# A change to a kernel

A Trainium2 kernel in Tile. Each change is traced through the code before it is run; then its result is given, and at the end why.

## The inputs

From the reference program:

~~~python
D_MODEL = 1024
BATCH = 1
SEQ = 2048
DEPTH = 1
DEC_BATCH = 8
DEC_SEQ = 1
PAST_LEN = 16384
PAGE_SIZE = 128
H_A = 4
DK = D_MODEL // 8
DV = D_MODEL // 8
QK_DIM = H_A * DK
V_DIM = H_A * DV
QKV_DIM = 2 * QK_DIM + V_DIM
CONV_A = 4
DELTA_CHUNK = 64
H_B = 4
D_B = D_MODEL // 8
SGU_DIM = H_B * D_B
SGU_CHUNK = 128
OFF_Z = QKV_DIM
OFF_BETA = OFF_Z + V_DIM
OFF_ALPHA = OFF_BETA + H_A
OFF_U = OFF_ALPHA + H_A
OFF_VB = OFF_U + SGU_DIM
IN_DIM = OFF_VB + SGU_DIM
MIX_DIM = V_DIM + SGU_DIM
D_FF = ((8 * D_MODEL // 3 + 127) // 128) * 128
CONV_F = 3
N_MOD = 6
EPS = 1e-6
kernel_name = "hymba_gdn_chunkmlp_convffn_adaln_step"
_first_inputs = setup_inputs
_narrow_inputs = setup_inputs
~~~

The reference program's inputs, by name, type and shape:

~~~text
x_prompt: float32 [1, 2048, 1024]
x_sample: float32 [8, 1, 1024]
state_delta: float32 [1, 8, 4, 128, 128]
state_qkv_conv: float32 [1, 8, 3, 1536]
state_ffn_conv: float32 [1, 8, 2, 5632]
c_prompt: float32 [1, 1024]
c_sample: float32 [8, 1024]
w_mod: float32 [1, 1024, 6144]
b_mod: float32 [1, 6144]
norm1: float32 [1, 1024]
w_in: float32 [1, 1024, 3080]
conv_qkv: float32 [1, 4, 1536]
a_log: float32 [1, 4]
dt_bias: float32 [1, 4]
gdn_norm: float32 [1, 128]
sgu_norm: float32 [1, 4, 128]
w_sgu: float32 [1, 4, 128, 128]
b_sgu: float32 [1, 4, 128]
w_out: float32 [1, 1024, 1024]
norm2: float32 [1, 1024]
w_up: float32 [1, 1024, 5632]
conv_ffn_w: float32 [1, 3, 5632]
conv_ffn_b: float32 [1, 5632]
w_down: float32 [1, 2816, 1024]
final_norm: float32 [1024]
~~~

## The kernel

This version passes the check below. Parts that the changes do not touch are left out, as marked.

~~~python
from contextlib import ExitStack
from itertools import chain
import numpy as np
import concourse.bass as bass
import concourse.tile as tile
from concourse import mybir
F32 = mybir.dt.float32
F32R = mybir.dt.float32r
BF16 = mybir.dt.bfloat16
AF = mybir.ActivationFunctionType
ALU = mybir.AluOpType
PSUM = bass.MemoryType.PSUM
DRAM = bass.MemoryType.DRAM
D = 1024
KT = 8
NS = 8
T = 2048
COLS = NS + T
NSEG = 4
SEG = 512
DFF = 2816
FT = 22
EPS = 1e-6
BIG = 1e30
HW = NS + T // 2
VEC = {}
_o = 0
for _n, _w in (("norm1", 8), ("norm2", 8), ("final", 8), ("b_mod", 48), ("cqkv", 48),
               ("cffn", 132), ("cffb", 44), ("gdn", 1), ("sgun", 4)):
    VEC[_n] = (_o, _w)
    _o += _w
NVEC = _o
NROW = 4 + 4 + 512 + 4
def trunk(ctx, tc, A, O):
    nc = tc.nc
    V, S_, G, PE = nc.vector, nc.scalar, nc.gpsimd, nc.tensor
    def pool(stack, name, bufs=1, **kw):
        return stack.enter_context(tc.tile_pool(name=name, bufs=bufs, **kw))
    con = pool(ctx, "con")
    dr = pool(ctx, "dr", space=DRAM)
    pg = pool(ctx, "pg", bufs=3, space=PSUM)
# ... lines 42 to 44 left out
    def psg():
        return pg.tile([128, 512], F32, tag="g", name="g")
    def pst():
        return pt.tile([128, 512], F32, tag="t", name="t")
    def psc():
        return pc.tile([128, 512], F32, tag="c", name="c")
    ident = con.tile([128, 128], F32, name="ident")
    upper = con.tile([128, 128], F32, name="upper")
    ones = con.tile([128, 128], F32, name="ones")
    vec = con.tile([128, NVEC], F32, name="vec")
    mod = con.tile([128, 48, 9], F32, name="mod")
    s1 = con.tile([128, 8, 9], F32, name="s1")
    s2 = con.tile([128, 8, 9], F32, name="s2")
    epst = con.tile([128, 1], F32, name="epst")
    halo = con.tile([128, 12, 3], F32, name="halo")
    halof = con.tile([128, 44, 2], F32, name="halof")
    nc.scalar.dma_start(out=vec, in_=A["vec"])
    nc.scalar.dma_start(out=ident, in_=A["ident"])
    nc.scalar.dma_start(out=upper, in_=A["upper"])
    V.memset(ones, 1.0)
    V.memset(epst, EPS)
    G.memset(halo, 0.0)
    G.memset(halof, 0.0)
    def vc(name, i=0, n=1):
        o, _ = VEC[name]
        return vec[:, o + i:o + i + n]
    x1d = [[dr.tile([128, HW], F32, name=f"x1d{i}_{k}") for k in range(KT)] for i in range(2)]
    h2d = [[dr.tile([128, HW], F32, name=f"h2d{i}_{k}") for k in range(KT)] for i in range(2)]
    def sub_lo(out, a, hi, eng=None):
        (eng or V).tensor_tensor(out=out, in0=a, in1=hi.bitcast(F32), op=ALU.subtract)
    def split(out_h, out_l, a, eng=None):
        S_.activation(out=out_h, in_=a, func=AF.Copy)
        sub_lo(out_l, a, out_h, eng)
    def blocks(W):
        n = -(-W // 512)
        return [(i * (W // n), W // n) for i in range(n)]
    def gemm_steps(ps, w, mov, c0, n, order=None):
        ks = order or range(len(mov))
        for k in ks:
            wh, wl = w[k]
            mh, ml = mov[k]
            PE.matmul(ps[:, :n], wh, mh[:, c0:c0 + n], start=k == ks[0], stop=False)
            PE.matmul(ps[:, :n], wh, ml[:, c0:c0 + n], start=False, stop=False)
            PE.matmul(ps[:, :n], wl, mh[:, c0:c0 + n], start=False, stop=k == ks[-1])
            yield 3 * n / 2400
    def run(steps):
        for _ in steps:
            pass
    def gemm(*a):
        run(gemm_steps(*a))
    def weave(main, side):
        now = ready = 0.0
        with tc.manual_schedule(engines={mybir.EngineType.PE}):
            for dt in main:
                now += dt
                while side and ready <= now:
                    step = next(side, None)
                    if step is None:
                        side = None
                    else:
                        now += step[0]
                        ready = now + step[1]
            if side:
                run(side)
    wp = pool(ctx, "wp")
    v4 = lambda a: a.rearrange("p (t i) -> p t i", t=4)
    def wslab(src):
        raw = wp.tile([128, 1024], F32, tag="wr", name="wr", bufs=2)
        nc.sync.dma_start(out=raw, in_=src)
        return raw
    def weight(src, p=wp, t=""):
        raw = wslab(src)
        wh = p.tile([128, 1024], F32R, tag="wh" + t, name="wh", bufs=2)
        wl = p.tile([128, 1024], F32R, tag="wl" + t, name="wl", bufs=2)
        split(wh, wl, raw)
        return [(wh[:, k * 128:(k + 1) * 128], wl[:, k * 128:(k + 1) * 128]) for k in range(KT)]
    def rstd_of(out, ps, n, width):
        S_.activation(out=out[:, :n], in_=ps[:, :n], func=AF.Sqrt, scale=1.0 / width,
                      bias=epst[0:out.shape[0], 0:1])
        V.reciprocal(out=out[:, :n], in_=out[:, :n])
    def token_rstd(pl, bank, acc, n, c):
        m = n // c
        ps = bank()
        for i in range(m):
            PE.matmul(ps[0:c, i:i + 1], acc[:, i * c:i * c + c], ones[:, 0:1], start=True, stop=True)
        r = pl.tile([128, 4], F32, tag="rtok", name="rtok", bufs=2)
        rstd_of(r[0:c], ps[0:c], m, D)
        ps = bank()
        for i in range(m):
            PE.matmul(ps[:, i * c:i * c + c], r[0:c, i:i + 1].to_broadcast([c, 128]), ident[0:c, 0:c],
                      start=True, stop=True)
        return ps
    st1 = ExitStack()
    stp = ExitStack()
    p1 = pool(stp, "p1", side="right", reuse_waits="tile")
    hp = pool(st1, "hp", bufs=8, reuse_waits="tile")
    pa = pool(st1, "pa", reuse_waits="tile")
    mp = pool(st1, "mp", bufs=8, reuse_waits="tile")
    def small(shape, tag, bufs=2):
        return p1.tile(list(shape), F32, tag=tag, name=tag, bufs=bufs)
    def nm():
        return p1.tile([128, 520], F32, tag="nm", name="nm", bufs=3)
    def cv():
        return p1.tile([128, 520], F32, tag="cv", name="cv", bufs=4)
    def lt():
        return pa.tile([128, 512], F32, tag="lt", name="lt", bufs=3)
    def sv(shape=(128, 1024)):
        return pa.tile(list(shape), F32, tag="sv", name="sv", bufs=3)
    def uvt():
        return p1.tile([128, 2, 520], F32, tag="uv", name="uv", bufs=2)
    def big(pl, tag, shape=(128, 16, 128)):
        return pl.tile(list(shape), F32, tag=tag, name=tag)
    wsT = p1.tile([128, 4, 128], F32, name="wsT")
    rows = p1.tile([128, NROW], F32, name="rows")
    maskneg = p1.tile([128, 128], F32, name="maskneg")
    nega = p1.tile([128, 4], F32, name="nega")
    wbah = p1.tile([128, 240], F32R, name="wbah")
    cact = p1.tile([128, 8, 32], F32, name="cact")
    raws = p1.tile([128, 12, 8], F32, name="raws")
    zs = p1.tile([128, 4, 8], F32, name="zs")
    us = p1.tile([128, 4, 8], F32, name="us")
    gvs = p1.tile([128, 4, 8], F32, name="gvs")
    dt_b, alog, bsg = rows[:, 0:4], rows[:, 4:8], rows[:, 8:520].rearrange("p (h i) -> p h i", h=4)
    w00 = rows[:, 520:524]
    nd = dr.tile([4, 16, 32, 32], F32, name="nd")
    td = dr.tile([4, 16, 32, 32], F32, name="td")
    def mod_group(b, slabs):
        ps = pm.tile([128, 512], F32, tag="m", name="m")
        for n in range(16):
            i2, k = divmod(n, KT)
            i = 0
            while i < 4:
                wm = next(slabs)
                w = min(wm.shape[1], 1024 - i * 256)
                c = b * 2048 + i2 * 1024 + i * 256
                nc.sync.dma_start(out=wm[:, 0:w], in_=A["w_mod"][k * 128:(k + 1) * 128, c:c + w])
                for j in range(w // 256):
                    PE.matmul(ps[32 * i:32 * i + 32, i2 * 256:i2 * 256 + 256], cact[:, k, :],
                              wm[:, j * 256:(j + 1) * 256], start=k == 0, stop=k == KT - 1,
                              tile_position=(0, 32 * i))
                    i += 1
            yield
        m = nm()
        S_.activation(out=m[:, 0:512], in_=ps, func=AF.Copy)
        tp = pst()
        for j in range(4):
            PE.transpose(tp[:, j * 128:(j + 1) * 128], m[:, j * 128:(j + 1) * 128], ident)
        for j in range(4):
            f0 = b * 16 + (j // 2) * 8 + j % 2
            V.tensor_tensor(out=mod[:, f0:f0 + 7:2, :],
                            in0=tp[:, j * 128:(j + 1) * 128].rearrange("p (i c) -> p i c", i=4)[:, :, 0:9],
                            in1=vc("b_mod", f0, 7)[:, 0:7:2].unsqueeze(2).to_broadcast([128, 4, 9]), op=ALU.add)
        yield
    def mp_slabs():
        while True:
            for tag in ("mh", "ml"):
                yield mp.tile([128, 520], F32, tag=tag, name="slab")[:, 0:512]
    def scale_of(out, sc, nrm):
        V.scalar_tensor_tensor(out=out, in0=mod[:, sc:sc + 8, :], scalar=1.0,
                               in1=vc(nrm, 0, 8).unsqueeze(2).to_broadcast([128, 8, 9]),
                               op0=ALU.add, op1=ALU.mult)
    def load_x(s):
        c0 = 0 if s == 0 else NS + SEG * s
        W = SEG + (NS if s == 0 else 0)
        x = []
        for k in range(0, KT, 2):
            t = pa.tile([128, 2, 520], F32, tag="kqx", name="x", bufs=4)
            nc.sync.dma_start(out=t[:, :, :W], in_=A["xT"][k * 128:(k + 2) * 128, c0:c0 + W].rearrange(
                "(k p) w -> p k w", p=128))
            x += [t[:, 0], t[:, 1]]
        return c0, W, x
    def norm_sum(x, W):
        acc = nm()
        for k in range(KT):
            if k == 0:
                S_.activation(out=acc[:, :W], in_=x[k][:, :W], func=AF.Square)
            else:
                sq = nm()
                S_.activation(out=sq[:, :W], in_=x[k][:, :W], func=AF.Square)
                G.tensor_tensor(out=acc[:, :W], in0=acc[:, :W], in1=sq[:, :W], op=ALU.add)
        rstd = nm()
        for c0, n in blocks(W):
            ps = token_rstd(p1, psc, acc[:, c0:c0 + n], n, 65 if n == 260 else 128)
            S_.activation(out=rstd[:, c0:c0 + n], in_=ps[:, :n], func=AF.Copy)
        return rstd
    def qkv_tile(ft, h, W, out=None):
        w = weight(A["w_in"][ft])
        off = W - SEG
        cr = cv()
        V.tensor_copy(out=cr[:, 0:3], in_=halo[:, ft, :])
        acc = cv()
        for c0, n in blocks(W):
            ps = psg()
            gemm(ps, w, h, c0, n)
            o = off if c0 == 0 else 0
            if o:
                V.tensor_copy(out=raws[:, ft, :], in_=ps[:, 0:o])
            d0 = c0 + o - off
            S_.activation(out=cr[:, 3 + d0:3 + d0 + n - o], in_=ps[:, o:n], func=AF.Copy)
            S_.activation(out=acc[:, d0:d0 + n - o], in_=ps[:, o:n], func=AF.Copy, scale=vc("cqkv", ft * 4 + 3))
        V.tensor_copy(out=halo[:, ft, :], in_=cr[:, SEG:SEG + 3])
        acc = acc[:, 0:SEG]
        for j in (2, 1, 0):
            V.scalar_tensor_tensor(out=acc, in0=cr[:, j:j + SEG], scalar=vc("cqkv", ft * 4 + j),
                                   in1=acc, op0=ALU.mult, op1=ALU.add)
        acc = v4(acc)
        out = acc if out is None else out
        S_.activation(out=out, in_=acc, func=AF.Silu)
        return out
    def ba_tile(s, h, W):
        off = W - SEG
        nt = 5 if s == 0 else 4
        raw = nm()
        for b0, n in blocks(W):
            ps = psg()
            for k in range(KT):
                for i in range(2):
                    PE.matmul(ps[:, :n], wbah[:, k * 16:k * 16 + 128], h[k][i][:, b0:b0 + n],
                              start=k == 0 and i == 0, stop=k == KT - 1 and i == 1)
            S_.activation(out=raw[0:32, b0:b0 + n], in_=ps[0:32, :n], func=AF.Copy)
        ps = pst()
        for t in range(nt):
            c = off + 128 * t if t < 4 else 0
            PE.transpose(ps[:, t * 32:t * 32 + 32], raw[0:32, c:c + 128], ident[0:32, 0:32])
        ba = small((128, 5, 16), "ba")
        V.tensor_copy(out=ba[:, :nt], in_=ps[:, :nt * 32].rearrange("p (t c) -> p t c", c=32)[:, :, 0:16])
        bt = ba.rearrange("p t c -> p c t")[:, :, 0:nt]
        beta, g, x, e = (small((128, 4, 5), n) for n in ("beta", "g", "gx", "ge"))
        N = slice(0, nt)
        bc = lambda a: a.unsqueeze(2).to_broadcast([128, 4, nt])
        V.tensor_tensor(out=beta[:, :, N], in0=bt[:, 0:4], in1=bt[:, 8:12], op=ALU.add)
        V.tensor_tensor(out=x[:, :, N], in0=bt[:, 4:8], in1=bt[:, 12:16], op=ALU.add)
        V.tensor_tensor(out=x[:, :, N], in0=x[:, :, N], in1=bc(dt_b), op=ALU.add)
        V.scalar_tensor_tensor(out=e[:, :, N], in0=x[:, :, N], scalar=-1.0, in1=x[:, :, N],
                               op0=ALU.mult, op1=ALU.max)
        S_.activation(out=e[:, :, N], in_=e[:, :, N], func=AF.Exp, scale=-1.0)
        S_.activation(out=beta[:, :, N], in_=beta[:, :, N], func=AF.Exp, scale=-1.0)
        S_.activation(out=e[:, :, N], in_=e[:, :, N], func=AF.Ln, bias=ones[:, 0:1])
        V.scalar_tensor_tensor(out=g[:, :, N], in0=x[:, :, N], scalar=0.0, in1=e[:, :, N],
                               op0=ALU.max, op1=ALU.add)
        V.tensor_tensor(out=g[:, :, N], in0=g[:, :, N], in1=bc(nega), op=ALU.mult)
        V.tensor_scalar(out=beta[:, :, N], in0=beta[:, :, N], scalar1=1.0, scalar2=None, op0=ALU.add)
        V.reciprocal(out=beta[:, :, N], in_=beta[:, :, N])
        ps = psc()
        PE.matmul(ps[:, 0:16], upper, g[:, :, 0:4], start=True, stop=True)
        PE.matmul(ps[:, 16:32], ones, g[:, :, 0:4], start=True, stop=True)
        gc = small((128, 32), "gc")
        V.tensor_copy(out=gc, in_=ps[:, 0:32])
        ed = small((128, 32), "ed")
        V.tensor_tensor(out=ed[:, 0:16], in0=gc[:, 16:32], in1=gc[:, 0:16], op=ALU.subtract)
        V.tensor_copy(out=ed[:, 16:32], in_=gc[:, 16:32])
        S_.activation(out=ed, in_=ed, func=AF.Exp)
        return beta, g, gc, ed
    def square_sum(src, out, tag):
        junk = p1.tile([128, 128], BF16, tag="jk" + tag, name="jk")
        S_.activation(out=junk, in_=src, func=AF.Square, accum_out=out)
    def k_head(hd, Z):
        kq, gc, ed, beta = Z["kq"][hd], Z["gc"], Z["ed"], Z["beta"]
        gb = psc()
        for t in range(4):
            u = hd * 4 + t
            PE.matmul(gb[:, t * 128:(t + 1) * 128], gc[:, u:u + 1].to_broadcast([128, 128]), ident,
                      start=True, stop=True)
        dm = Z["A"][:, hd * 4:hd * 4 + 4, :]
        for t in range(4):
# ... lines 310 to 312 left out
        S_.activation(out=dm, in_=dm, func=AF.Exp)
        S_.activation(out=Z["eg"][:, hd], in_=v4(gb), func=AF.Exp)
# ... lines 315 to 321 left out
        cd = Z["cd"][:, hd * 4:hd * 4 + 4]
        V.tensor_scalar(out=c, in0=sk, scalar1=EPS, scalar2=None, op0=ALU.add)
        V.reciprocal(out=c, in_=c)
        V.tensor_tensor(out=c, in0=c, in1=beta[:, hd, 0:4], op=ALU.mult)
        V.tensor_tensor(out=cd, in0=c, in1=ed[:, hd * 4:hd * 4 + 4], op=ALU.mult)
        for t in range(4):
            S_.activation(out=Z["ktok"][:, t, hd, :], in_=tk[:, t * 128:(t + 1) * 128], func=AF.Copy,
                          scale=cd[:, t:t + 1])
        gr = psc()
        for t in range(4):
            PE.matmul(gr[:, t * 128:(t + 1) * 128], kq[:, t, 0, :], kq[:, t, 0, :], start=True, stop=True)
        for t in range(4):
            V.scalar_tensor_tensor(out=Z["N"][:, hd * 4 + t, :], in0=gr[:, t * 128:(t + 1) * 128],
                                   scalar=c[:, t:t + 1], in1=dm[:, t, :], op0=ALU.mult, op1=ALU.mult)
    def q_head(hd, Z):
# ... lines 337 to 340 left out
        for t in range(4):
            square_sum(tq[:, t * 128:(t + 1) * 128], Z["ssq"][:, 1, hd * 4 + t:hd * 4 + t + 1], "q")
        gr = psc()
        for t in range(4):
            PE.matmul(gr[:, t * 128:(t + 1) * 128], kq[:, t, 0, :], kq[:, t, 1, :], start=True, stop=True)
        for t in range(4):
            u = hd * 4 + t
# ... lines 348 to 352 left out
    def v_head(hd, vf, Z):
        tv = pst()
        for t in range(4):
            PE.transpose(tv[:, t * 128:(t + 1) * 128], vf[:, t, :], ident)
        for t in range(4):
            S_.activation(out=Z["vtok"][:, t, hd, :], in_=tv[:, t * 128:(t + 1) * 128], func=AF.Copy,
                          scale=Z["rt"][:, hd * 4 + t:hd * 4 + t + 1])
    def solve_load(Z):
        for b in range(4):
            nc.scalar.dma_start(out=nd[b].rearrange("u j i -> j u i"),
                                in_=Z["N"][32 * b:32 * b + 32, :, 32 * b:32 * b + 32])
        NB, TB = sv((64, 32, 32)), sv((64, 32, 32))
        nc.scalar.dma_start(out=NB, in_=nd.rearrange("b u j i -> (b u) j i"))
        G.memset(TB, 0.0)
        G.memset(TB.rearrange("p i c -> p (i c)")[:, 0:1024:33], 1.0)
        Z["NB"], Z["TB"], Z["TP"] = NB, TB, pa.tile([64, 256], F32, tag="TP", name="TP")
    def solve_steps(Z, js):
        NB, TB, TP = Z["NB"], Z["TB"], Z["TP"]
        for j in js:
            r, w = 31 - j, j + 1
            tmp = TP[:, 0:r * w].rearrange("p (i c) -> p i c", i=r)
            V.tensor_tensor(out=tmp, in0=NB[:, j, j + 1:32].unsqueeze(2).to_broadcast([64, r, w]),
                            in1=TB[:, j:j + 1, 0:w].to_broadcast([64, r, w]), op=ALU.mult)
            V.tensor_tensor(out=TB[:, j + 1:32, 0:w], in0=TB[:, j + 1:32, 0:w], in1=tmp, op=ALU.subtract)
    def solve_merge(Z):
        N, TT = Z["N"], Z["TT"]
        u32 = lambda a: a.rearrange("p (u c) -> p u c", u=16)
        nc.scalar.dma_start(out=td.rearrange("b u i c -> (b u) i c"), in_=Z["TB"])
        Tn = lt()
# ... lines 382 to 384 left out
        V.transpose(out=tr, in_=Tn)
# ... lines 386 to 388 left out
        TA = sv((128, 16, 64))
        V.memset(TA[0:32, :, 32:64], 0.0)
        for b in range(2):
            V.tensor_copy(out=TA[32 * b:32 * b + 32, :, 32 * b:32 * b + 32], in_=Tn[32 * b:32 * b + 32])
        px = psc()
        for u in range(16):
            for b1 in (0, 2):
                r1, r2 = 32 * b1, 32 * b1 + 32
                PE.matmul(px[r2:r2 + 32, u * 32:u * 32 + 32], N[r1:r1 + 32, u, r2:r2 + 32], Tn[r1:r1 + 32, u, :],
                          start=True, stop=True, tile_position=(r1, r2))
        Xs = u32(lt())
        for b1 in (0, 2):
            r2 = 32 * b1 + 32
            V.tensor_copy(out=Xs[r2:r2 + 32], in_=u32(px)[r2:r2 + 32])
        py = psc()
        for u in range(16):
            for b1 in (0, 2):
                r1, r2 = 32 * b1, 32 * b1 + 32
                PE.matmul(py[r1:r1 + 32, u * 32:u * 32 + 32], Xs[r2:r2 + 32, u, :], TT[r2:r2 + 32, u, r2:r2 + 32],
                          start=True, stop=True, tile_position=(r2, r1))
            PE.matmul(py[32:64, u * 32:u * 32 + 32], TT[32:64, u, 32:64], Xs[32:64, u, :],
                      start=True, stop=True, tile_position=(32, 32))
        for b1 in (0, 2):
            r1, r2 = 32 * b1, 32 * b1 + 32
            V.tensor_scalar(out=TT[r1:r1 + 32, :, r2:r2 + 32], in0=u32(py)[r1:r1 + 32],
                            scalar1=-1.0, scalar2=None, op0=ALU.mult)
        V.tensor_scalar(out=TA[32:64, :, 0:32], in0=u32(py)[32:64], scalar1=-1.0, scalar2=None, op0=ALU.mult)
        X2 = sv((128, 16, 64))
        u64 = lambda a: a.rearrange("p (u c) -> p u c", u=8)
        for hf in range(2):
            px = psc()
            for u in range(8):
                v = hf * 8 + u
                PE.matmul(px[64:128, u * 64:u * 64 + 64], N[0:64, v, 64:128], TA[0:64, v, :],
                          start=True, stop=True, tile_position=(0, 64))
            V.tensor_copy(out=X2[64:128, hf * 8:hf * 8 + 8], in_=u64(px)[64:128])
            py = psc()
            for u in range(8):
                v = hf * 8 + u
                PE.matmul(py[0:64, u * 64:u * 64 + 64], X2[64:128, v, :], TT[64:128, v, 64:128],
                          start=True, stop=True, tile_position=(64, 0))
            V.tensor_scalar(out=TT[0:64, hf * 8:hf * 8 + 8, 64:128], in0=u64(py)[0:64],
                            scalar1=-1.0, scalar2=None, op0=ALU.mult)
    def scan(Z):
        kq, ed, so = Z["kq"], Z["ed"], Z["so"]
        hs = [slice(h * 128, (h + 1) * 128) for h in range(4)]
        for t in range(4):
            S = Z["S"]
# ... lines 437 to 452 left out
            S2 = pa.tile([128, 512], F32, tag="S", name="S", bufs=2)
# ... lines 454 to 467 left out
        q2 = small((128, 16), "q2")
        V.tensor_scalar(out=q2, in0=Z["ssq"][:, 1, :], scalar1=EPS, scalar2=128.0 * EPS, op0=ALU.add, op1=ALU.mult)
        f = small((128, 16), "f")
        V.scalar_tensor_tensor(out=f, in0=Z["so"], scalar=1.0 / 128, in1=q2, op0=ALU.mult, op1=ALU.add)
        S_.activation(out=f, in_=f, func=AF.Sqrt)
        V.reciprocal(out=f, in_=f)
# ... lines 474 to 478 left out
    def gdn_post(Z, z, W, mix):
        off = W - SEG
        o = Z["vtok"]
        for h in range(4):
            tp = pst()
            for t in range(4):
                PE.transpose(tp[:, t * 128:(t + 1) * 128], o[:, t, h, :], ident)
            V.scalar_tensor_tensor(out=z[:, h, :], in0=tp, scalar=vc("gdn"), in1=z[:, h, :],
                                   op0=ALU.mult, op1=ALU.mult)
            mh, ml = mix[h]
            split(mh[:, off:W], ml[:, off:W], z[:, h, :])
    def act_steps(i, hx, W, func, out, smp):
        w = weight(A["w_in"][i])
        off = W - SEG
        for c0, n in blocks(W):
            ps = psg()
            yield from gemm_steps(ps, w, hx, c0, n)
            o = off if c0 == 0 else 0
            if o:
                S_.activation(out=smp, in_=ps[:, 0:o], func=func)
            d0 = c0 + o - off
            S_.activation(out=out[:, d0:d0 + n - o], in_=ps[:, o:n], func=func)
    def act_tile(*a):
        run(act_steps(*a))
# ... lines 503 to 514 left out
        S_.activation(out=ss, in_=ss, func=AF.Sqrt, scale=1.0 / 128, bias=epst[:, 0:1])
        V.reciprocal(out=ss, in_=ss)
# ... lines 517 to 519 left out
        ps = pst()
        for t in range(4):
            PE.matmul(ps[:, t * 128:(t + 1) * 128], v[:, t * 128:(t + 1) * 128], wsT[:, h, :], start=True, stop=True)
        V.scalar_tensor_tensor(out=v4(v), in0=v4(ps), scalar=vc("sgun", h),
                               in1=bsg[:, h:h + 1, :].to_broadcast([128, 4, 128]), op0=ALU.mult, op1=ALU.add)
        G.tensor_tensor(out=v, in0=v, in1=u, op=ALU.mult)
        mh, ml = mix[4 + h]
# ... lines 527 to 529 left out
        for ft in fts:
# ... lines 531 to 544 left out
    def modulate(x, W, rstd, sc, sh0):
        off = W - SEG
        for k in range(KT):
            h = x[k]
            G.tensor_tensor(out=h[:, :W], in0=h[:, :W], in1=rstd[:, :W], op=ALU.mult)
            V.tensor_scalar(out=h[:, off:W], in0=h[:, off:W], scalar1=sc[:, k, 0:1],
                            scalar2=mod[:, sh0 + k, 0:1], op0=ALU.mult, op1=ALU.add)
            if off:
                V.tensor_tensor(out=h[:, :off], in0=h[:, :off], in1=sc[:, k, 1:9], op=ALU.mult)
                V.tensor_tensor(out=h[:, :off], in0=h[:, :off], in1=mod[:, sh0 + k, 1:9], op=ALU.add)
            yield k, h
    def norm_h(x, W, rstd):
        out = []
        for k, h in modulate(x, W, rstd, s1, 0):
            hh = hp.tile([128, 520], F32R, tag="hh", name="hh")
            hl = hp.tile([128, 520], F32R, tag="hl", name="hl")
            split(hh[:, :W], hl[:, :W], h[:, :W])
            out.append((hh, hl))
        return out
    def norm_h2(x, c0, W):
        rstd = norm_sum(x, W)
        for k, h in modulate(x, W, rstd, s2, 24):
            nc.sync.dma_start(out=h2d[c0 // HW][k][:, c0 % HW:c0 % HW + W], in_=h[:, :W])
    sbuf = {}
    def sblk(n, w):
        if n not in sbuf:
            if not sbuf:
                sbuf["tile"], sbuf["next"] = sv(), 0
            sbuf[n] = sbuf["tile"][:, sbuf["next"]:sbuf["next"] + w]
            sbuf["next"] += w
        return sbuf[n]
    def s48(n):
        return sblk(n, 32).rearrange("p (h s) -> p h s", h=4)
# ... lines 578 to 582 left out
        V.tensor_copy(out=nq[:, :, 0:2, :], in_=stq[:, :, 1:3, :])
        V.tensor_copy(out=nq[:, :, 2, :], in_=raws)
# ... lines 585 to 590 left out
        V.tensor_tensor(out=skf, in0=raws, in1=bw(3), op=ALU.mult)
# ... lines 592 to 594 left out
        S_.activation(out=skf, in_=skf, func=AF.Silu)
        return sk
    def load_state(b):
        s0 = nm()[:, 0:512].rearrange("p (h v) -> p h v", h=4)
        nc.sync.dma_start(out=s0, in_=A["st_delta"][b].rearrange("h k v -> k h v"))
        return s0
    def smp_delta(sk, beta, g):
        pr = sblk("pr", 96).rearrange("p (c h s) -> p c h s", c=3, h=4)
        V.tensor_tensor(out=pr[:, 0:2], in0=sk[:, 0:2], in1=sk[:, 0:2], op=ALU.mult)
        V.tensor_tensor(out=pr[:, 2], in0=sk[:, 0], in1=sk[:, 1], op=ALU.mult)
        ps = pst()
        PE.matmul(ps[:, 0:96], ones, pr.rearrange("p c h s -> p (c h s)"), start=True, stop=True)
        rqk = pr[:, 0:2]
        S_.activation(out=rqk.rearrange("p c h s -> p (c h s)"), in_=ps[:, 0:64], func=AF.Sqrt, bias=epst[:, 0:1])
        qk = s48("qk")
        V.tensor_copy(out=flat(qk), in_=ps[:, 64:96])
        V.reciprocal(out=rqk, in_=rqk)
        V.tensor_scalar(out=rqk[:, 0], in0=rqk[:, 0], scalar1=128.0 ** -0.5, scalar2=None, op0=ALU.mult)
        V.tensor_tensor(out=sk[:, 0:2], in0=sk[:, 0:2], in1=rqk, op=ALU.mult)
        V.tensor_tensor(out=qk, in0=qk, in1=rqk[:, 0], op=ALU.mult)
        V.tensor_tensor(out=qk, in0=qk, in1=rqk[:, 1], op=ALU.mult)
        ps = pst()
# ... lines 617 to 622 left out
        V.tensor_copy(out=flat(bb), in_=ps[:, 0:32])
        S_.activation(out=flat(eg), in_=ps[:, 32:64], func=AF.Exp)
        pq = pst()
        pv = pq[:, 0:64].rearrange("p (h s c) -> p c h s", h=4, s=8)
        for b in range(NS):
            s0 = load_state(b)
            for h in range(4):
                c = (h * 8 + b) * 2
                PE.matmul(pq[:, c:c + 2], s0[:, h, :], sk[:, 0:2, h, b], start=True, stop=True)
        vn, o = s48("vn"), s48("os")
        V.tensor_tensor(out=vn, in0=pv[:, 1], in1=eg, op=ALU.mult)
        V.tensor_tensor(out=vn, in0=sk[:, 2], in1=vn, op=ALU.subtract)
        V.tensor_tensor(out=vn, in0=vn, in1=bb, op=ALU.mult)
        V.tensor_tensor(out=o, in0=pv[:, 0], in1=eg, op=ALU.mult)
        V.tensor_tensor(out=qk, in0=qk, in1=vn, op=ALU.mult)
        V.tensor_tensor(out=o, in0=o, in1=qk, op=ALU.add)
        return vn, o, eg
    def smp_gate(o):
        qk = s48("qk")
        V.tensor_tensor(out=qk, in0=o, in1=o, op=ALU.mult)
        ps = pst()
        PE.matmul(ps[:, 0:32], ones, flat(qk), start=True, stop=True)
        rs = s48("rs")
        rstd_of(flat(rs), ps, 32, 128)
        V.tensor_tensor(out=o, in0=o, in1=rs, op=ALU.mult)
        V.scalar_tensor_tensor(out=o, in0=o, scalar=vc("gdn"), in1=zs, op0=ALU.mult, op1=ALU.mult)
        return o
    def smp_state(sk, vn, eg):
# ... lines 651 to 654 left out
        V.tensor_copy(out=kv, in_=tp[0:32, 0:256].rearrange("p (c i) -> p c i", c=2))
        for b in range(NS):
# ... lines 657 to 660 left out
            ps = pst()
            PE.matmul(ps, kv[:, 0, :], vm.rearrange("p h i -> p (h i)"), start=True, stop=True)
            for h in range(4):
                V.scalar_tensor_tensor(out=s0[:, h, :], in0=s0[:, h, :], scalar=eg[:, h, b:b + 1],
                                       in1=ps[:, h * 128:(h + 1) * 128], op0=ALU.mult, op1=ALU.add)
            nc.sync.dma_start(out=O["nd_s"][b].rearrange("h k v -> k h v"), in_=s0)
    def smp_sgu():
        sq = s48("ssq_s")
        V.tensor_tensor(out=sq, in0=gvs, in1=gvs, op=ALU.mult)
        ps = pst()
        PE.matmul(ps[:, 0:32], ones, flat(sq), start=True, stop=True)
        rs = s48("rs_s")
        rstd_of(flat(rs), ps, 32, 128)
        V.tensor_tensor(out=gvs, in0=gvs, in1=rs, op=ALU.mult)
        V.tensor_tensor(out=gvs, in0=gvs, in1=vc("sgun", 0, 4).unsqueeze(2).to_broadcast([128, 4, 8]), op=ALU.mult)
        nc.scalar.dma_start(out=O["sgu_v"], in_=gvs)
        o = sq
        V.tensor_tensor(out=o, in0=gvs, in1=w00.unsqueeze(2).to_broadcast([128, 4, 8]), op=ALU.mult)
        V.tensor_tensor(out=o, in0=o, in1=bsg[:, :, 0:1].to_broadcast([128, 4, 8]), op=ALU.add)
        V.tensor_tensor(out=o, in0=o, in1=us, op=ALU.mult)
        return o
    def smp_mix(mix, k0, o):
        for k in range(4):
            mh, ml = mix[k0 + k]
            V.tensor_copy(out=mh[:, 0:NS], in_=o[:, k, :])
            sub_lo(ml[:, 0:NS], o[:, k, :], mh[:, 0:NS])
    c = nm()[:, 0:72].rearrange("p (k c) -> p k c", k=8)
    nc.scalar.dma_start(out=c, in_=A["cT"])
    V.memset(cact, 0.0)
    S_.activation(out=cact[:, :, 0:9], in_=c, func=AF.Silu)
# ... lines 691 to 694 left out
    wbav = wbah[:, 0:128].rearrange("p (k c) -> p k c", k=8)
    S_.activation(out=wbav[:, :, 0:8], in_=wba, func=AF.Copy)
    sub_lo(wbav[:, :, 8:16], wba, wbav[:, :, 0:8])
    c0, W, x = load_x(0)
    rstd = norm_sum(x, W)
    first = [wp.tile([128, 1024], F32, tag="wr", name="wr", bufs=2) for _ in range(2)]
    first += [sv() for _ in range(3)]
    first += [uvt().rearrange("p a b -> p (a b)")[:, 0:1024]]
    for pl, tag in ((pa, "nz"), (pa, "ve"), (p1, "TT"), (pa, "A"), (pa, "ktok")):
        t = pl.tile([128, 2, 1024], F32, tag=tag, name=tag)
        first += [t[:, 0], t[:, 1]]
    for _ in mod_group(0, iter(first)):
        pass
    nc.scalar.dma_start(out=wsT, in_=A["wsT"])
    G.tensor_tensor(out=wsT, in0=wsT, in1=upper.unsqueeze(1).to_broadcast([128, 4, 128]), op=ALU.mult)
    V.tensor_scalar(out=maskneg, in0=upper, scalar1=-1.0, scalar2=BIG, op0=ALU.add, op1=ALU.mult)
    S_.activation(out=nega, in_=alog, func=AF.Exp)
    V.tensor_scalar(out=nega, in0=nega, scalar1=-1.0, scalar2=None, op0=ALU.mult)
    scale_of(s1, 8, "norm1")
    S0 = pa.tile([128, 512], F32, tag="S", name="S", bufs=2)
    V.memset(S0, 0.0)
    def begin(s, h, W, extra=iter(())):
        Z = {}
# ... lines 718 to 725 left out
        Z["kq"] = [pa.tile([128, 4, 2, 128], F32, tag="kqx", name="kq", bufs=4) for _ in range(4)]
        for hd in range(4):
            qkv_tile(4 + hd, h, W, Z["kq"][hd][:, :, 0, :])
            k_head(hd, Z)
            for _ in range(2):
                next(extra, None)
        S_.activation(out=Z["rt"], in_=Z["ssq"][:, 0, :], func=AF.Sqrt, bias=epst[:, 0:1])
        solve_load(Z)
        return Z
# ... lines 735 to 737 left out
    Z = begin(0, h, W, extra)
    for s in range(NSEG):
        Z["S"] = state
        Z["TT"] = big(p1, "TT")
        G.memset(Z["TT"], 0.0)
        for hd in range(4):
# ... lines 744 to 746 left out
            for _ in range(4):
                next(extra, None)
        solve_merge(Z)
        Z["vtok"] = big(pa, "ve", (128, 4, 4, 128))
        for hd in range(4):
            v_head(hd, qkv_tile(8 + hd, h, W), Z)
            for _ in range(4):
                next(extra, None)
        for _ in extra:
            pass
        if s == 0:
            sk = smp_conv()
            vn, o_s, eg_s = smp_delta(sk, Z["beta"], Z["g"])
        mix = [(mp.tile([128, 520], F32R, tag="mh", name="mh"), mp.tile([128, 520], F32R, tag="ml", name="ml"))
               for _ in range(KT)]
        for hd in range(4):
            sgu(hd, h, W, mix)
# ... lines 764 to 773 left out
        if s == NSEG - 1:
            nc.scalar.dma_start(out=O["nd_p"].rearrange("h k v -> k h v"),
                                in_=state.rearrange("p (h v) -> p h v", h=4))
            nc.scalar.dma_start(out=O["nqkv_p"], in_=halo)
        last = (c0, W, mix)
        if s + 1 < NSEG:
            c0, W, x = load_x(s + 1)
            h = norm_h(x, W, norm_sum(x, W))
        xa = big(p1, "TT", (128, 4, 520))
        x1 = [xa[:, k] for k in range(4)]
        for _ in range(2):
            t = uvt()
            x1 += [t[:, 0], t[:, 1]]
        out_proj(range(4), *last, x1)
        if s + 1 < NSEG:
            Z = begin(s + 1, h, W)
        if s == 0:
            smp_state(sk, vn, eg_s)
        out_proj(range(4, KT), *last, x1)
        if s + 1 < NSEG:
            norm_h2(x1, *last[:2])
    st1.close()
    st2 = ExitStack()
    hp2 = pool(st2, "hp2", bufs=8, reuse_waits="tile")
    q1 = pool(st2, "q1", reuse_waits="tile")
    rot = [0]
    def psd():
        rot[0] += 1
        pl, tag = ((pc, "c"), (pt, "t"), (pm, "m"))[rot[0] * 2 % 5 // 2]
        return pl.tile([128, 512], F32, tag=tag, name="d")
    def load_h2(c0, W):
        out = []
        for k in range(KT):
            raw = q1.tile([128, HW], F32, tag="acc", name="stage", bufs=4)
            nc.sync.dma_start(out=raw[:, :W], in_=h2d[c0 // HW][k][:, :W])
            hh = hp2.tile([128, HW], F32R, tag="hh", name="hh")
            hl = hp2.tile([128, HW], F32R, tag="hl", name="hl")
            split(hh[:, :W], hl[:, :W], raw[:, :W])
            out.append((hh, hl))
        return out
    def up(ft, h2, W):
        off = W - 1024
        w = weight(A["w_up"][ft])
        raw = q1.tile([128, 2 + 1024], F32, tag="raw", name="raw", bufs=3)
        V.tensor_copy(out=raw[:, 0:2], in_=halof[:, ft, :])
        acc = q1.tile([128, HW], F32, tag="acc", name="acc", bufs=4)
        for b0, n in blocks(W):
            ps = psg()
            gemm(ps, w, h2, b0, n)
            o = off if b0 == 0 else 0
            if o:
                V.tensor_copy(out=nfs[:, ft, 1, :], in_=ps[:, 0:o])
                V.scalar_tensor_tensor(out=acc[:, 0:o], in0=ps[:, 0:o], scalar=vc("cffn", ft * 3 + 2),
                                       in1=pref[:, ft, :], op0=ALU.mult, op1=ALU.add)
            d0 = b0 + o - off
            S_.activation(out=raw[:, 2 + d0:2 + d0 + n - o], in_=ps[:, o:n], func=AF.Copy)
            S_.activation(out=acc[:, b0 + o:b0 + n], in_=ps[:, o:n], func=AF.Identity,
                          scale=vc("cffn", ft * 3 + 2), bias=vc("cffb", ft))
        V.tensor_copy(out=halof[:, ft, :], in_=raw[:, 1024:1026])
        for j in (1, 0):
            V.scalar_tensor_tensor(out=acc[:, off:W], in0=raw[:, j:j + 1024], scalar=vc("cffn", ft * 3 + j),
                                   in1=acc[:, off:W], op0=ALU.mult, op1=ALU.add)
        return acc
    def pair(i, h2, W):
        a = up(i, h2, W)
        S_.activation(out=a[:, :W], in_=a[:, :W], func=AF.Silu)
        b = up(FT + i, h2, W)
        V.tensor_tensor(out=a[:, :W], in0=a[:, :W], in1=b[:, :W], op=ALU.mult)
        mh = q1.tile([128, HW], F32R, tag="midh", name="midh", bufs=3)
        ml = q1.tile([128, HW], F32R, tag="midl", name="midl", bufs=3)
        split(mh[:, :W], ml[:, :W], a[:, :W])
        return mh, ml
    def down(i0, mids, W, xa, blks=None, after=None):
        off = W - 1024
        w = [weight(A["w_down"][i0 + j], q2, "d") for j in range(len(mids))]
        for b0, n in blks or blocks(W):
            for ft in range(KT):
                ps = psd()
                gemm(ps, [w[j][ft] for j in range(len(mids))], mids, b0, n)
                o = off if b0 == 0 else 0
                if o:
                    smp = q2.tile([128, 8], F32, tag="smp", name="smp", bufs=2)
                    V.tensor_tensor(out=smp, in0=ps[:, 0:o], in1=mod[:, 40 + ft, 1:9], op=ALU.mult)
                    V.tensor_tensor(out=xa[ft][:, 0:o], in0=xa[ft][:, 0:o], in1=smp, op=ALU.add)
                V.scalar_tensor_tensor(out=xa[ft][:, b0 + o:b0 + n], in0=ps[:, o:n], scalar=mod[:, 40 + ft, 0:1],
                                       in1=xa[ft][:, b0 + o:b0 + n], op0=ALU.mult, op1=ALU.add)
            if after:
                after(b0, n)
    def final(c0, b0, n, xa, fast=False):
        acc = q2.tile([128, 512], F32, tag="sq", name="sacc", bufs=3)
        for k in range(KT):
            if k == 0:
                S_.activation(out=acc[:, :n], in_=xa[k][:, b0:b0 + n], func=AF.Square)
            else:
                sq = q2.tile([128, 512], F32, tag="sq", name="sq", bufs=3)
                S_.activation(out=sq[:, :n], in_=xa[k][:, b0:b0 + n], func=AF.Square)
                (V if fast else G).tensor_tensor(out=acc[:, :n], in0=acc[:, :n], in1=sq[:, :n], op=ALU.add)
        r = token_rstd(q2, psd, acc, n, n // 4 if n % 128 else 128)
        for k in range(KT):
            V.scalar_tensor_tensor(out=xa[k][:, b0:b0 + n], in0=xa[k][:, b0:b0 + n], scalar=vc("final", k),
                                   in1=r[:, :n], op0=ALU.mult, op1=ALU.mult)
            nc.sync.dma_start(out=O["yT"][k * 128:(k + 1) * 128, c0 + b0:c0 + b0 + n], in_=xa[k][:, b0:b0 + n])
    h2 = load_h2(0, HW)
    norm_h2(x1, *last[:2])
    stp.close()
    q2 = pool(st2, "q2", side="right", reuse_waits="tile")
    stf = q2.tile([128, 44, 2, 8], F32, name="stf")
    pref = q2.tile([128, 44, 8], F32, name="pref")
    nfs = q2.tile([128, 44, 2, 8], F32, name="nfs")
    nc.scalar.dma_start(out=stf, in_=A["st_ffn"])
    wf = vc("cffn", 0, 132).rearrange("p (f j) -> p f j", j=3)
    tmf = q2.tile([128, 512], F32, tag="sq", name="tmf", bufs=3)[:, 0:352].rearrange("p (f s) -> p f s", f=44)
    V.tensor_tensor(out=pref, in0=stf[:, :, 0, :], in1=wf[:, :, 0:1].to_broadcast([128, 44, 8]), op=ALU.mult)
    V.tensor_tensor(out=tmf, in0=stf[:, :, 1, :], in1=wf[:, :, 1:2].to_broadcast([128, 44, 8]), op=ALU.mult)
    V.tensor_tensor(out=pref, in0=pref, in1=tmf, op=ALU.add)
    V.tensor_tensor(out=pref, in0=pref, in1=vc("cffb", 0, 44).unsqueeze(2).to_broadcast([128, 44, 8]), op=ALU.add)
    V.tensor_copy(out=nfs[:, :, 0, :], in_=stf[:, :, 1, :])
    done = None
    for hf in range(2):
        c0, W = (0, HW) if hf == 0 else (HW, 1024)
        h2 = load_h2(c0, W) if hf else h2
        pend = None
        for c in range(FT // 2):
            m0 = pair(2 * c, h2, W)
            if c == 0:
                for b in blocks(HW) if hf else ():
                    final(0, *b, done)
                xa = []
                for k in range(KT):
                    x = q2.tile([128, HW], F32, tag="xa", name="xa", bufs=8)
                    nc.sync.dma_start(out=x[:, :W], in_=x1d[c0 // HW][k][:, :W])
                    xa.append(x)
            if pend:
                down(*pend, W, xa)
            m1 = pair(2 * c + 1, h2, W)
            pend = (2 * c, [m0, m1])
        if hf == 0:
            down(*pend, W, xa)
            done = xa
    down(*pend, W, xa, [(0, 512), (512, 256), (768, 256)], lambda b0, n: final(c0, b0, n, xa, n < 512))
    nc.scalar.dma_start(out=O["nffn_p"], in_=halof)
    nc.scalar.dma_start(out=O["nffn_s"], in_=nfs)
    st2.close()
def _layout(i):
    f = lambda n: np.asarray(i[n])
    fm = lambda v, n: v.reshape(n, 128, -1).transpose(1, 0, 2).reshape(128, -1)
    x = np.concatenate([f("x_sample")[:, 0], f("x_prompt")[0]], 0)
    c = np.concatenate([f("c_prompt"), f("c_sample")], 0)
    w_in = f("w_in")[0]
    cols = np.concatenate([w_in[:, 0:2048], w_in[:, 2056:3080]], 1)
    tiles = lambda w: w.reshape(8, 128, -1, 128).transpose(2, 1, 0, 3).reshape(-1, 128, 1024)
    vec = np.concatenate([
        fm(f("norm1")[0], 8), fm(f("norm2")[0], 8), fm(f("final_norm"), 8), fm(f("b_mod")[0], 48),
        fm(f("conv_qkv")[0].T, 12), fm(f("conv_ffn_w")[0].T, 44), fm(f("conv_ffn_b")[0], 44),
        f("gdn_norm")[0][:, None], f("sgu_norm")[0].T], 1)
    w_sgu = f("w_sgu")[0]
    b_sgu = f("b_sgu")[0]
    rows = np.concatenate([f("dt_bias")[0], f("a_log")[0], b_sgu.reshape(-1), w_sgu[:, 0, 0]])
    st_q = f("state_qkv_conv")[0].transpose(2, 1, 0).reshape(12, 128, 3, 8).transpose(1, 0, 2, 3)
    st_f = f("state_ffn_conv")[0].transpose(2, 1, 0).reshape(44, 128, 2, 8).transpose(1, 0, 2, 3)
    return {
        "xT": x.T, "cT": c.T.reshape(8, 128, 9).transpose(1, 0, 2), "w_mod": f("w_mod")[0],
        "w_in": tiles(cols), "w_ba": w_in[:, 2048:2056].reshape(8, 128, 8).transpose(1, 0, 2),
        "w_out": tiles(f("w_out")[0]), "w_up": tiles(f("w_up")[0]),
        "w_down": f("w_down")[0].reshape(22, 128, 1024),
        "vec": vec, "rows": rows, "wsT": w_sgu.transpose(2, 0, 1),
        "st_qkv": st_q, "st_ffn": st_f, "st_delta": f("state_delta")[0],
        "ident": np.eye(128, dtype=np.float32), "upper": np.triu(np.ones((128, 128), np.float32)),
    }
_OUTS = {
    "yT": (D, COLS), "nd_p": (4, 128, 128), "nd_s": (8, 4, 128, 128), "nqkv_p": (128, 12, 3),
    "nqkv_s": (128, 12, 3, 8), "nffn_p": (128, 44, 2), "nffn_s": (128, 44, 2, 8), "sgu_v": (128, 4, 8),
}
def _unpack(r):
    y = r["yT"].T
    q_p = r["nqkv_p"].transpose(2, 1, 0).reshape(1, 1, 3, 1536)
    f_p = r["nffn_p"].transpose(2, 1, 0).reshape(1, 1, 2, 5632)
    q_s = r["nqkv_s"].transpose(3, 2, 1, 0).reshape(1, 8, 3, 1536)
    f_s = r["nffn_s"].transpose(3, 2, 1, 0).reshape(1, 8, 2, 5632)
    sv = r["sgu_v"].transpose(2, 1, 0).reshape(1, 8, 1, 4, 128)
    c = np.ascontiguousarray
    return (c(y[NS:])[None], c(y[:NS])[:, None], r["nd_p"][None, None], r["nd_s"][None],
            c(q_p), c(q_s), c(f_p), c(f_s), c(sv))
def build(nc, arrays):
    A = {n: nc.dram_tensor(f"in_{n}", a.shape, F32, kind="ExternalInput").ap() for n, a in arrays.items()}
    O = {n: nc.dram_tensor(f"out_{n}", s, F32, kind="ExternalOutput").ap() for n, s in _OUTS.items()}
    with tile.TileContext(nc, schedule_with_timeline_sim=True) as tc:
        with ExitStack() as ctx:
            trunk(ctx, tc, A, O)
def kernel(**inputs):
    import concourse.bacc as bacc
    from concourse.bass_utils import run_bass_kernel_spmd
    arrays = {n: np.ascontiguousarray(a) for n, a in _layout(inputs).items()}
    nc = bacc.Bacc("TRN2", target_bir_lowering=False, num_devices=1)
    build(nc, arrays)
    r = run_bass_kernel_spmd(nc, [{f"in_{n}": a for n, a in arrays.items()}], core_ids=[0])
    return _unpack({n: np.asarray(r.results[0][f"out_{n}"]).reshape(s) for n, s in _OUTS.items()})
~~~

## The check

Each version is built for the chip and then run in the instruction-level simulator with its race detector on. The run must end, and the outputs must be finite and agree with the reference within bounds. A version can fail by a data race, a semaphore race, a deadlock, NaN or inf, wrong values, a read of memory that it has not written, or a refusal by the build. The simulator fills memory that was never written with NaN and refuses most reads of bytes that still belong to an earlier tile. Tile gives a tile its slot at its first write; tiles of one tag take their slots in the order in which the code first writes them, while other ready work may be reordered; a deadlock over slots is found when the kernel is built.

## Change 1, to the kernel above

~~~diff
--- before.py
+++ after.py
@@ -122,13 +122,22 @@
         S_.activation(out=out[:, :n], in_=ps[:, :n], func=AF.Sqrt, scale=1.0 / width,
                       bias=epst[0:out.shape[0], 0:1])
         V.reciprocal(out=out[:, :n], in_=out[:, :n])
-    def token_rstd(pl, bank, acc, n, c):
+    def token_sums(acc, n, c, banks, first=True, last=True):
+        out = []
+        for i in range(n // c):
+            ps = banks[i * len(banks) // (n // c)]
+            out.append(ps[0:c, i:i + 1])
+            PE.matmul(out[i], acc[:, i * c:i * c + c], ones[:, 0:1], start=first, stop=last)
+        return out if len(banks) > 1 else [ps[0:c, 0:n // c]]
+    def token_rstd(pl, bank, sums, n, c):
         m = n // c
-        ps = bank()
-        for i in range(m):
-            PE.matmul(ps[0:c, i:i + 1], acc[:, i * c:i * c + c], ones[:, 0:1], start=True, stop=True)
         r = pl.tile([128, 4], F32, tag="rtok", name="rtok", bufs=2)
-        rstd_of(r[0:c], ps[0:c], m, D)
+        i = 0
+        for ps in sums:
+            w = ps.shape[1]
+            S_.activation(out=r[0:c, i:i + w], in_=ps, func=AF.Sqrt, scale=1.0 / D, bias=epst[0:c, 0:1])
+            i += w
+        V.reciprocal(out=r[0:c, 0:m], in_=r[0:c, 0:m])
         ps = bank()
         for i in range(m):
             PE.matmul(ps[:, i * c:i * c + c], r[0:c, i:i + 1].to_broadcast([c, 128]), ident[0:c, 0:c],
@@ -224,7 +233,8 @@
                 G.tensor_tensor(out=acc[:, :W], in0=acc[:, :W], in1=sq[:, :W], op=ALU.add)
         rstd = nm()
         for c0, n in blocks(W):
-            ps = token_rstd(p1, psc, acc[:, c0:c0 + n], n, 65 if n == 260 else 128)
+            c = 65 if n == 260 else 128
+            ps = token_rstd(p1, psc, token_sums(acc[:, c0:c0 + n], n, c, [psc()]), n, c)
             S_.activation(out=rstd[:, c0:c0 + n], in_=ps[:, :n], func=AF.Copy)
         return rstd
     def qkv_tile(ft, h, W, out=None):
@@ -834,14 +844,16 @@
             V.scalar_tensor_tensor(out=acc[:, off:W], in0=raw[:, j:j + 1024], scalar=vc("cffn", ft * 3 + j),
                                    in1=acc[:, off:W], op0=ALU.mult, op1=ALU.add)
         return acc
-    def pair(i, h2, W):
+    def pair(i, h2, W, parts=1):
         a = up(i, h2, W)
         S_.activation(out=a[:, :W], in_=a[:, :W], func=AF.Silu)
         b = up(FT + i, h2, W)
-        V.tensor_tensor(out=a[:, :W], in0=a[:, :W], in1=b[:, :W], op=ALU.mult)
         mh = q1.tile([128, HW], F32R, tag="midh", name="midh", bufs=3)
         ml = q1.tile([128, HW], F32R, tag="midl", name="midl", bufs=3)
-        split(mh[:, :W], ml[:, :W], a[:, :W])
+        for j in range(parts):
+            c = slice(W // parts * j, W // parts * (j + 1))
+            V.tensor_tensor(out=a[:, c], in0=a[:, c], in1=b[:, c], op=ALU.mult)
+            split(mh[:, c], ml[:, c], a[:, c])
         return mh, ml
     def down(i0, mids, W, xa, blks=None, after=None):
         off = W - 1024
@@ -857,22 +869,39 @@
                     V.tensor_tensor(out=xa[ft][:, 0:o], in0=xa[ft][:, 0:o], in1=smp, op=ALU.add)
                 V.scalar_tensor_tensor(out=xa[ft][:, b0 + o:b0 + n], in0=ps[:, o:n], scalar=mod[:, 40 + ft, 0:1],
                                        in1=xa[ft][:, b0 + o:b0 + n], op0=ALU.mult, op1=ALU.add)
-            if after:
-                after(b0, n)
-    def final(c0, b0, n, xa, fast=False):
+                if after:
+                    after(b0, n, ft)
+    def final_sum(b0, n, xa, eng):
+        c = n // 4 if n % 128 else 128
         acc = q2.tile([128, 512], F32, tag="sq", name="sacc", bufs=3)
+        banks = [psg(), psg()] if eng is PE else None
         for k in range(KT):
-            if k == 0:
-                S_.activation(out=acc[:, :n], in_=xa[k][:, b0:b0 + n], func=AF.Square)
+            sq = acc if k == 0 else q1.tile([128, 2 + 1024], F32, tag="raw", name="sq", bufs=3)[:, 0:512]
+            S_.activation(out=sq[:, :n], in_=xa[k][:, b0:b0 + n], func=AF.Square)
+            if eng is PE:
+                ps = token_sums(sq, n, c, banks, k == 0, k == KT - 1)
+            elif k:
+                eng.tensor_tensor(out=acc[:, :n], in0=acc[:, :n], in1=sq[:, :n], op=ALU.add)
+            if k < KT - 1:
+                yield
+        if eng is not PE:
+            ps = token_sums(acc, n, c, [psd()])
+        yield token_rstd(q2, psd, ps, n, c), acc
+    def final_out(c0, b0, n, xa, sums, eng):
+        for s in sums:
+            pass
+        r, acc = s
+        if eng is G:
+            S_.activation(out=acc[:, :n], in_=r[:, :n], func=AF.Copy)
+        for k in range(KT):
+            x = xa[k][:, b0:b0 + n]
+            if eng is G:
+                S_.activation(out=x, in_=x, func=AF.Copy, scale=vc("final", k))
+                G.tensor_tensor(out=x, in0=x, in1=acc[:, :n], op=ALU.mult)
             else:
-                sq = q2.tile([128, 512], F32, tag="sq", name="sq", bufs=3)
-                S_.activation(out=sq[:, :n], in_=xa[k][:, b0:b0 + n], func=AF.Square)
-                (V if fast else G).tensor_tensor(out=acc[:, :n], in0=acc[:, :n], in1=sq[:, :n], op=ALU.add)
-        r = token_rstd(q2, psd, acc, n, n // 4 if n % 128 else 128)
-        for k in range(KT):
-            V.scalar_tensor_tensor(out=xa[k][:, b0:b0 + n], in0=xa[k][:, b0:b0 + n], scalar=vc("final", k),
-                                   in1=r[:, :n], op0=ALU.mult, op1=ALU.mult)
-            nc.sync.dma_start(out=O["yT"][k * 128:(k + 1) * 128, c0 + b0:c0 + b0 + n], in_=xa[k][:, b0:b0 + n])
+                V.scalar_tensor_tensor(out=x, in0=x, scalar=vc("final", k), in1=r[:, :n], op0=ALU.mult, op1=ALU.mult)
+            (nc.scalar if n == 256 else nc.sync).dma_start(
+                out=O["yT"][k * 128:(k + 1) * 128, c0 + b0:c0 + b0 + n], in_=x)
     h2 = load_h2(0, HW)
     norm_h2(x1, *last[:2])
     stp.close()
@@ -897,7 +926,7 @@
             m0 = pair(2 * c, h2, W)
             if c == 0:
                 for b in blocks(HW) if hf else ():
-                    final(0, *b, done)
+                    final_out(0, *b, done, final_sum(*b, done, G), V)
                 xa = []
                 for k in range(KT):
                     x = q2.tile([128, HW], F32, tag="xa", name="xa", bufs=8)
@@ -905,12 +934,22 @@
                     xa.append(x)
             if pend:
                 down(*pend, W, xa)
-            m1 = pair(2 * c + 1, h2, W)
+            m1 = pair(2 * c + 1, h2, W, 2 if hf and 2 * c + 2 == FT else 1)
             pend = (2 * c, [m0, m1])
         if hf == 0:
             down(*pend, W, xa)
             done = xa
-    down(*pend, W, xa, [(0, 512), (512, 256), (768, 256)], lambda b0, n: final(c0, b0, n, xa, n < 512))
+    sums = {}
+    def finish(b0, n, ft):
+        if ft == 0:
+            sums[b0] = final_sum(b0, n, xa, PE if b0 else G)
+        if ft < KT - 1:
+            next(sums[b0])
+        elif b0 == 512:
+            final_out(c0, 0, 512, xa, sums[0], G)
+    down(*pend, W, xa, [(0, 512), (512, 256), (768, 256)], finish)
+    for b0 in (512, 768):
+        final_out(c0, b0, 256, xa, sums[b0], V)
     nc.scalar.dma_start(out=O["nffn_p"], in_=halof)
     nc.scalar.dma_start(out=O["nffn_s"], in_=nfs)
     st2.close()
~~~

### Trace

1. Hunks in the diff's order.
   - `token_rstd` is cut in two. `token_sums` writes per-token sums into columns of one or more PSUM banks. `token_rstd` takes the list of sums, writes tag "rtok" (2 slots), then one `bank()`.
   - `norm_sum` passes `[psc()]` as the single bank (tag "c").
   - `pair` gains `parts`, which cuts the multiply and `split` into column ranges of tags "acc", "midh" and "midl".
   - `down` calls `after(b0, n, ft)` once per feature tile.
   - `final` becomes the generator `final_sum` (tag "sq", 3 slots; squares now in tag "raw", 3 slots; for PE two `psg()` banks, tag "g") and `final_out` (scaling and stores).
   - The call sites become the second-half finals of `done`, `pair(..., 2 if ...)`, `finish`, and two trailing `final_out` calls.

2. `token_sums` with one bank. In `norm_sum`, W = 520 gives two blocks of 260, so c = 65 and there are 4 columns. W = 512 gives c = 128 and 4 columns. `banks[i * 1 // 4]` is always index 0. Each column is its own group with start and stop both true; the start clears bits and not data, as the Trainium skill's PSUM page states, so finished columns survive. The return `ps[0:c, 0:n // c]` covers exactly the written columns, and `r[0:c, 0:m]` is filled before the reciprocal.

3. `token_sums` with two banks. n = 256 is a multiple of 128, so c = 128 and n // c = 2. i = 0 maps to bank 0 and i = 1 to bank 1. Could a start in one column clear the bits of another open group? Each bank holds one column, so k = 0 starts one group per bank and k = 1..7 add to it. The same PSUM page's hazard of two open groups in a bank is avoided. Each returned `ps` has width 1, so `r` columns 0 and 1 are written.

4. `pair` with `parts` = 2 runs only for `hf` = 1, c = 10, where W = 1024. The slices are 0:512 and 512:1024, which cover every column that `down` reads from `midh` and `midl`. With `parts` = 1 the slice is 0:W, the former range.

5. Finals of `done`: `blocks(1032)` is three blocks of 344; 344 % 128 is 88, so c = 86 with four columns. `eng` is G: squares go to "raw" tiles and G adds them into `acc`, all SBUF operands. The loop `for s in sums` runs the generator to its last yield, the pair `(token_rstd, acc)`. Each "raw" tile is released by its own add, so three slots suffice. `V` reads one PSUM input, `r`, and writes SBUF, which is legal.

6. Last `down`, block (0, 512), `eng` G. At `ft` = 0 `finish` makes `sums[0]`, and `next` runs k = 0; `ft` = 6 runs k = 6. `x[k]` is final for that block when `ft` = k is done. At `ft` = 7 `b0` is 0, so neither branch runs; k = 7 is left over. One "sq" slot is held.

7. Block (512, 256), `eng` PE. At `ft` = 0 the generator takes a second "sq" slot and `banks = [psg(), psg()]`: call these g1 and g2. Its matmuls at k = 0 first write both. `pg = pool(ctx, "pg", bufs=3, space=PSUM)` gives tag "g" three slots, and the last `up` tiles in it have been read by then. So g1 and g2 take two and one remains. `ft` = 1..6 run k = 1..6, each with a "raw" tile freed by its two matmuls. At `ft` = 7 `final_out(c0, 0, 512, xa, sums[0], G)` ends block 0: its k = 7 square takes a "raw" slot, the G add frees it, and `acc` is rewritten by Copy before G reads it. No bank of tag "g" is involved. `sums[512]` is still at k = 6: its k = 7 matmuls and the `Sqrt` reads of g1 and g2 have not been written in the code.

8. Block (768, 256), `eng` PE. At `ft` = 0 a third "sq" slot is taken (three in all, so that tag fits) and two more banks, g3 and g4. Matmul i = 0 first writes g3, which takes the third slot. Matmul i = 1 first writes g4, which needs a slot that g1 or g2 has released.

9. When is g1 released? Only after all its accessors: matmuls k = 0..7 of block 512 and the `Sqrt` in `token_rstd`. Those last ones are emitted by `for b0 in (512, 768): final_out(...)`, after `down` has ended and after k = 0..6 of block 768. Could the scheduler bring them forward past the blocked g4 matmul, since they do not read block 768's data?

10. Block 512's k = 7 needs a square tile from tag "raw", `bufs=3`. In code order, the "raw" tiles before it are those of block 768 for k = 1..6, which must be first written earlier. The tile for k = 1 is read by one matmul into g3 and one into g4; the second must follow g4's k = 0 matmul on the same tile. So k = 1, 2 and 3 fill the three "raw" slots and none is released. The first write of k = 4 blocks, and block 512's k = 7 square stands behind k = 4, 5 and 6.

11. The cycle is closed: g4 waits for g1's release; g1's release waits for block 512's k = 7 matmuls; those wait for a "raw" tile; that tile waits for releases which need g4. Reordering ready work does not break it, since every link is a data dependence or a slot in tag order. `down`'s own `psd()` tiles use tags c, t and m and free no "g" slot.

12. Remaining places. The stores of n = 256 go on `nc.scalar`, the others on `nc.sync`, to disjoint columns of `yT`. `S_.activation(out=x, in_=x, ...)` is an in-place copy of one tile, tracked by its accesses. In `down`, `smp` and the sample columns occur only with W = 1032, not in the last `down`. Parts of `out_proj`, `scan` and others are left out, but neither changed tag use in the tail depends on them.

13. Weighing: the arithmetic, PSUM groups and column ranges hold. The one fault is the demand for four "g" banks where three exist, with the two older banks finished only after code that needs the fourth. It is met on every schedule. The forecast is a slot deadlock, found when the kernel is built.

Verdict before the run: it deadlocks (chance of passing: 4 in 100).

### Result

The version deadlocked.

~~~text
DeadlockException: Deadlock detected!
Tile g_22576 (needed by I-22579, InstMatmult from kernel.py::130) is waiting for a slot of tag 'g' (without tag= or offset=, a tile's tag is its name) of pool 'pg' (bufs=3); all of that tag's slots are held by g_22440, g_22441, g_22575.
Tile sq_22624 (needed by I-22625, InstActivation from kernel.py::880) is waiting for a slot of tag 'raw' of pool 'q1' (bufs=3); all of that tag's slots are held by sq_22588, sq_22600, sq_22612.
If the tiles on a line above must be live at the same time, raise bufs= for their tag or give some of them another tag.
  line 1007, in kernel: build(nc, arrays)
  line 999, in build: with tile.TileContext(nc, schedule_with_timeline_sim=True) as tc:
~~~

## Trying a fix

Steps 8 to 11 found it: g_22576 is g4, g_22440 and g_22441 are g1 and g2, g_22575 is g3. The "raw" line is step 10's: sq_22624 is the square for k = 4 of block 768. Block 512 must finish before block 768 takes banks.

~~~diff
--- before.py
+++ after.py
@@ -948,7 +948,7 @@
         elif b0 == 512:
             final_out(c0, 0, 512, xa, sums[0], G)
+            final_out(c0, 512, 256, xa, sums[512], V)
     down(*pend, W, xa, [(0, 512), (512, 256), (768, 256)], finish)
-    for b0 in (512, 768):
-        final_out(c0, b0, 256, xa, sums[b0], V)
+    final_out(c0, 768, 256, xa, sums[768], V)
     nc.scalar.dma_start(out=O["nffn_p"], in_=halof)
     nc.scalar.dma_start(out=O["nffn_s"], in_=nfs)
~~~

Block 512's k = 7 square, last matmuls and `Sqrt` reads now precede block 768's first bank, so g1 and g2 can be released without g4, and "raw" drains. `xa[7]` is already final at `ft` = 7. "sq" still needs at most three slots. The early `psd()` tile of `token_rstd` is released by its own reads, and block 768 writes other columns of `xa`. A race hidden by the build failure remains the main risk. Chance of passing: 90 in 100.

The patched version passed the check.

The run confirms that the build gets past the slots and that the outputs agree; the patched version was not run on a chip. The patch cures the fault. "Block 512 must finish" asks too much: its k = 7 square had to get its "raw" slot before block 768's squares filled that tag, and the generator writes the last matmuls and the `Sqrt` reads in the same step. Its scaling and stores first write no tile, so by the same rules they could stay after `down`. That late place is given up. The `G` finals take no "g" bank, so no other place needs mending.

## Why change 1 failed

Tiles of one tag are first written in code order, and a slot is freed only after its tile's last access: the first half is among the check's stated rules, the second is the wait that the message shows. Before the change `after(b0, n)` ran `final` whole at the end of each block, and its sums went to a `psd()` bank. No reduction was left unfinished while the next one opened, and none took a "g" slot.

On a chip. The build stops while the instructions are being ordered, so no program exists and nothing reaches a chip.

The trace in hindsight. The forecast of a slot deadlock was right, and steps 7 to 11 decided it. Recounted: `blocks(1032)` gives three blocks of 344 with c = 86, n = 256 gives two columns in two banks, and 2 * 10 + 2 equals `FT`. The result settles step 9's question: reordering could not bring block 512's last matmuls forward. It does not test the arithmetic steps, but the patched version keeps that arithmetic and passes. The finding did not rest on left-out lines.

To carry over. When a reduction becomes a generator advanced across loop trips, count the slots it still holds when the next one opens. If the next one needs one of them, check that the steps that free it can run first: they must not need the next one's results, nor a tile that stands behind the next one's tiles in a tag which those tiles fill and cannot free without that slot.
